# A change to a kernel

A Trainium2 kernel in raw Bass for eight cores. Each change is traced through the code before it is run; then its result is given, and at the end why.

## The inputs

From the reference program:

~~~python
D_MODEL = 1024
BATCH = 1
SEQ = 1024
DEPTH = 1
HEAD_DIM = 64
SWA_Q_HEADS = 8
SWA_KV_HEADS = 2
SWA_GROUP = SWA_Q_HEADS // SWA_KV_HEADS
WINDOW = 128
BLOCK = 128
FOX_HEADS = 8
ROPE_THETA = 10000.0
SWA_Q_W = SWA_Q_HEADS * HEAD_DIM
SWA_KV_W = SWA_KV_HEADS * HEAD_DIM
FOX_W = FOX_HEADS * HEAD_DIM
MIX_WIDTH = SWA_Q_W + FOX_W
IN_PROJ_W = SWA_Q_W + 2 * SWA_KV_W + 3 * FOX_W + FOX_HEADS
PEER_HEADS = 8
PEER_N_KEYS = 128
PEER_N_EXPERTS = PEER_N_KEYS ** 2
PEER_QUERY_DIM = 256
PEER_HALF = PEER_QUERY_DIM // 2
PEER_TOPK = 16
PEER_CHUNK = 128
PLE_DIM = 256
RMS_EPS = 1e-6
kernel_name = "hymba_swa_fox_peer_layer"
_drawn_inputs = setup_inputs
def setup_inputs(seed: int = 0) -> dict:
    key = jax.random.key(seed)
    ks = jax.random.split(key, 20)
    f32 = jnp.float32
    D = D_MODEL
    def nrm(k, shape, scale):
        return jax.random.normal(k, shape, f32) * scale
    def gain(k, shape):
        return 1.0 + 0.02 * jax.random.normal(k, shape, f32)
    return {
        "x": jax.random.normal(ks[0], (BATCH, SEQ, D), f32),
        "p": jax.random.normal(ks[1], (DEPTH, BATCH, SEQ, PLE_DIM), f32),
        "norm_mix_g": gain(ks[2], (DEPTH, D)),
        "w_in": nrm(ks[3], (DEPTH, D, IN_PROJ_W), D ** -0.5),
        "b_forget": jax.random.uniform(ks[4], (DEPTH, FOX_HEADS), f32, 1.0, 4.0),
        "sinks": nrm(ks[5], (DEPTH, SWA_Q_HEADS), 0.5),
        "g_out_a": gain(ks[6], (DEPTH, SWA_Q_W)),
        "g_out_b": gain(ks[7], (DEPTH, FOX_W)),
        "w_out": nrm(ks[8], (DEPTH, MIX_WIDTH, D), MIX_WIDTH ** -0.5),
        "norm_ffn_g": gain(ks[9], (DEPTH, D)),
        "w_query": nrm(ks[10], (DEPTH, D, PEER_HEADS * PEER_QUERY_DIM), D ** -0.5),
        "sub_keys": nrm(ks[11], (DEPTH, 2, PEER_N_KEYS, PEER_HALF), PEER_HALF ** -0.5),
        "expert_u": nrm(ks[12], (DEPTH, PEER_N_EXPERTS, D), D ** -0.5),
        "expert_v": nrm(ks[13], (DEPTH, PEER_N_EXPERTS, D), PEER_HEADS ** -0.5),
        "norm_ple_g": gain(ks[14], (DEPTH, D)),
        "w_ple_gate": nrm(ks[15], (DEPTH, D, D), D ** -0.5),
        "w_ple_proj": nrm(ks[16], (DEPTH, PLE_DIM, D), PLE_DIM ** -0.5),
        "norm_final_g": gain(ks[17], (D,)),
    }
def setup_inputs(seed=0):
    import zlib
    import numpy as np
    out = dict(_drawn_inputs(seed))
    spreads = {}
    factors = {'sinks': 7.428,
     'g_out_a': 10.719,
     'g_out_b': 11.135,
     'norm_ffn_g': 10.625,
     'norm_ple_g': 64.0,
     'norm_final_g': 8.299}
    for name, (base, spread) in spreads.items():
        noise = np.random.default_rng([zlib.crc32(name.encode()), seed]).standard_normal(out[name].shape)
        drawn = base * np.exp(spread * noise) if base else spread * noise
        out[name] = __import__('jax').numpy.asarray(drawn.astype(out[name].dtype))
    for name, factor in factors.items():
        out[name] = (out[name] * factor).astype(out[name].dtype)
    return out
~~~

## The kernel

This version passes the check below. Parts that the changes do not touch are left out, as marked.

~~~python
from contextlib import ExitStack
import numpy as np
import concourse.bass as bass
from concourse import mybir
F32 = mybir.dt.float32
F32R = mybir.dt.float32r
BF16 = mybir.dt.bfloat16
U32 = mybir.dt.uint32
ACT = mybir.ActivationFunctionType
ALU = mybir.AluOpType
AX = mybir.AxisListType
NCORES = 8
P = 128
# ... lines 14 to 16 left out
D = 1024
DC = D // P
HALF = 512
HEAD = 64
SWA_HEADS, SWA_KV, FOX_HEADS = 8, 2, 8
PAIRS = 4
# ... lines 23 to 29 left out
PEER_HEADS, KEYS, TOPK = 8, 128, 16
SEL = PEER_HEADS * TOPK
# ... lines 32 to 36 left out
def spread(ap, at, n):
    shape = list(ap.shape)
    return ap.unsqueeze(at).broadcast_to(shape[:at] + [n] + shape[at:])
def joined(ap):
    return ap.rearrange("p a b -> p (a b)")
class Tools:
    def __init__(self, nc):
        self.nc, self.held = nc, []
    def sem(self, name):
        self.held.append(self.nc.alloc_semaphore(name=name))
        return self.held[-1]
# ... lines 48 to 53 left out
    def sb(self, ctx, name, shape, dt=F32, side="left"):
        return ctx.enter_context(self.nc.sbuf_tensor(name, shape, dt, side=side))
    def ps(self, ctx, name, shape, dt=F32):
        return ctx.enter_context(self.nc.psum_tensor(name, shape, dt))
class Chain:
    def __init__(self, engine, sem):
        self.engine, self.sem, self.n = engine, sem, 0
# ... lines 61 to 64 left out
def three_passes(pe, out, lhs_hi, lhs_lo, rhs_hi, rhs_lo, first=True, last=True):
# ... lines 66 to 68 left out
class Pieces:
    VALUES, QUERIES, KEYS = range(0, DC), range(DC, 2 * DC), range(2 * DC, 2 * DC + PAIRS)
    N = KEYS.stop
    RAW, SLOTS = 5, 3
    def __init__(self, tl, first, ctx, d):
# ... lines 74 to 78 left out
        self.loaded = first.sems("piece_loaded", self.N - 1) + [tl.sem("piece_last_loaded")]
# ... lines 80 to 86 left out
        self.raw = tl.sb(self.raw_ctx, "piece_raw", [P, self.RAW, D], F32, "right")
# ... lines 88 to 109 left out
    def load(self, sp, p):
        if self.RAW <= p < self.N - 1:
            self.wait_split(sp, p - self.RAW)
        sp.dma_start(self.held(p), self.source(p)).then_inc(self.loaded[p], 16)
    def gain_keys(self, pool, p):
        pool.wait_ge(self.loaded[p], 16)
        rows = self.held(p).rearrange("p (k f) -> p k f", k=DC)
        pool.tensor_tensor(rows, rows, spread(self.gain[:], 2, P), ALU.mult).then_inc(self.gained, 1)
    def split_hi(self, act, p):
        act.wait_ge(self.loaded[p], 16)
        if p >= DC + self.SLOTS:
            act.wait_ge(self.used, p - DC - self.SLOTS + 1)
        if p in self.KEYS:
            act.wait_ge(self.gained, p - self.KEYS.start + 1)
            act.copy(self.parts(p)[0], self.held(p)).then_inc(self.hi_ready, 1)
        else:
            act.mul(self.parts(p)[0], self.held(p), self.row_gain(p)).then_inc(self.hi_ready, 1)
    def split_lo(self, engine, p):
        hi, lo = self.parts(p)
        engine.wait_ge(self.hi_ready, p + 1)
        if p in self.KEYS:
            q = engine.tensor_tensor(lo, self.held(p), hi.bitcast(F32), ALU.subtract)
        else:
            q = engine.scalar_tensor_tensor(out=lo, in0=self.held(p), scalar=self.row_gain(p), in1=hi.bitcast(F32),
                                            op0=ALU.mult, op1=ALU.subtract)
        q.then_inc(self.last_lo_ready if p == self.N - 1 else self.lo_ready, 1)
# ... lines 136 to 139 left out
def values_and_queries(nc, tl, d, const, banks, h, v, swa_k, queries, xt_hi, xt_lo, rstd, pieces):
# ... lines 141 to 147 left out
    with ExitStack() as ctx:
# ... lines 149 to 180 left out
        def _(sp):
# ... lines 182 to 208 left out
            sp.dma_start(const["ident"][:], d["ident"][:, :]).then_inc(ident_loaded, 16)
            sp.wait_ge(ident_loaded, 16)
        @block.scalar
        def _(act):
            def hi(i):
                act.wait_ge(xt_loaded[i], 16)
                act.copy(xt_hi[:, :, cols(i)], xt_in[:, i % XT]).then_inc(hi_ready, 1)
# ... lines 216 to 244 left out
            for p in range(EARLY.stop, pieces.KEYS.start + pieces.SLOTS):
                pieces.split_hi(act, p)
        @block.vector
        def _(dve):
            def lo(i):
                dve.wait_ge(hi_ready, i + 1)
                dve.tensor_tensor(xt_lo[:, :, cols(i)], xt_in[:, i % XT], xt_hi[:, :, cols(i)].bitcast(F32),
                                  ALU.subtract).then_inc(lo_ready, 1)
# ... lines 253 to 256 left out
            def keep(i):
# ... lines 258 to 261 left out
                if t >= PREV:
                    dve.tensor_scalar(v[:, t, 0:V_FOX], o[:, 0, 0:V_FOX], rstd[:, t:t + 1], None, ALU.mult)
                    dve.tensor_scalar(swa_k[:, t - PREV, :], o[:, 1, V_PART:V_PART + P], rstd[:, t:t + 1], None, ALU.mult)
                keep_fox_values(dve, v, rstd, t, joined(o)).then_inc(out_read, 1)
            def split(which):
                for p in which:
                    pieces.split_lo(dve, p)
# ... lines 269 to 285 left out
            split(range(EARLY.stop, pieces.KEYS.start))
            dve.wait_ge(pieces.used, DC)
            dve.tensor_scalar(queries[:], joined(out[Q_TURN % OUTS]), rstd[:, OWN:OWN + 1], None, ALU.mult) \
                .then_inc(out_read, 1)
            split(pieces.KEYS[:pieces.SLOTS])
            keep(NB - 2)
        @block.gpsimd
        def _(pool):
# ... lines 294 to 296 left out
            for p in pieces.KEYS[:pieces.SLOTS]:
                pieces.gain_keys(pool, p)
        @block.tensor
        def _(pe):
            def bank_free(turn):
                if turn >= OUTS:
                    pe.wait_ge(out_read, turn - OUTS + 1)
# ... lines 304 to 318 left out
            def own_queries():
                bank_free(Q_TURN)
                for k in range(DC):
                    pieces.wait_split(pe, DC + k)
                    w = pieces.parts(DC + k)
                    for n in range(2):
                        now = slice(n * HALF, (n + 1) * HALF)
                        q = three_passes(pe, out[Q_TURN % OUTS][:, n, :], xt_hi[:, k, cols(0)], xt_lo[:, k, cols(0)],
                                         w[0][:, now], w[1][:, now], k == 0, k == DC - 1)
# ... lines 328 to 338 left out
def keys_and_decay(nc, tl, ctx, d, const, banks, xt_hi, xt_lo, rstd, v, swa_k, queries, pieces, att, scratch):
# ... lines 340 to 352 left out
    z, z_neg, neg_abs, e, soft, low, log_f, after = (
        tl.sb(ctx, f"kd_{n}", [P, NB, FOX_HEADS])
        for n in ("z", "z_neg", "neg_abs", "e", "soft", "low", "log_f", "after"))
# ... lines 356 to 362 left out
    turned = banks["turned"][:].rearrange("p (a c) t -> p a c t", a=2)
# ... lines 364 to 383 left out
    turned_ready = tl.sem("kd_turned_ready")
# ... lines 385 to 392 left out
    def halves(u):
        return slice(u * HEAD, (u + 1) * HEAD)
    def heads_of(kind, part, u, half):
        if kind == SWA:
            return att["swa_q_" + part][halves(half), u * PAIRS:(u + 1) * PAIRS, :]
        return att["fox_q_" + part][halves(half), :, :].rearrange("p (c u) t -> p c u t", u=2)[:, :, u, :]
# ... lines 399 to 405 left out
    def keep_head_lo(dve, c, u):
        k = att["fox_k"][2 * c + u]
        dve.tensor_tensor(k[halves(1 - u), :], keys_f32[halves(u), :], k[halves(u), :].bitcast(F32),
                          ALU.subtract).then_inc(lo_read, 1)
    def keep_head_hi(act, c, u):
        act.copy(att["fox_k"][2 * c + u][halves(u), :], keys_f32[halves(u), :]).then_inc(hi_read, 1)
# ... lines 412 to 418 left out
    def sync(sp):
        pieces.load(sp, pieces.N - 1)
        for to, src in ((bias, d["b_forget"].partition_broadcast(P)), (later, d["later"][:, :]),
# ... lines 422 to 425 left out
            sp.dma_start(to[:], src).then_inc(small_loaded, 16)
        sp.wait_ge(filled, 3)
        sp.wait_ge(parts_ready, 1)
        for rows, n, part in ((att["key_rows"], 0, key_hi), (att["key_rows"], 1, key_lo),
                              (query_rows, 2, query_hi), (query_rows, 3, query_lo)):
            sp.dma_start(rows[n * FOX_HEADS:(n + 1) * FOX_HEADS, :].bitcast(F32), part[:].bitcast(F32)) \
                .then_inc(placed, 16)
        sp.wait_ge(placed, 64)
    def scalar(act):
# ... lines 435 to 446 left out
        act.copy(rstd_row[:, 0:HALF], turned[:, 0].rearrange("p c t -> p (c t)")).then_inc(row_ready, 1)
# ... lines 448 to 450 left out
        act.copy(token_sums[:], total[:, 0, 0:NB * FOX_HEADS]).then_inc(sums_kept, 1)
        act.wait_ge(turned_ready, 1)
        for kind in (FOX, SWA):
            for u in range(2):
                for to in range(2):
                    q = act.mul(heads_of(kind, "hi", u, to), turned[halves(u), kind, :, :], SCALE)
# ... lines 457 to 459 left out
    def gpsimd(pool):
        pool.wait_ge(rstd_split, 1)
        for part, of in ((rstd_diag_hi, rstd_hi), (rstd_diag_lo, rstd_lo)):
            pool.tensor_tensor(part[:], spread(const["ident"][:], 1, NB), spread(of[:].bitcast(F32), 2, P), ALU.mult) \
# ... lines 464 to 468 left out
        pieces.split_lo(pool, pieces.N - 1)
        pool.wait_ge(placed, 64)
        pool.wait_ge(small_loaded, 16 * N_SMALL)
        pool.tensor_tensor(att["fox_rows"][:], spread(query_rows[:].bitcast(F32), 1, FOX_HEADS),
                           spread(head_pick[:], 2, P), ALU.mult).then_inc(masked, 1)
    def vector(dve):
        chain = Chain(dve, step)
        def scale(c):
# ... lines 477 to 479 left out
            dve.tensor_tensor(keys_f32[:], joined(out[c % 2][:]), rstd_row[:], ALU.mult) \
                .then_inc(scaled_ready, 1)
        def rotate(x, heads, block_of, to):
            n = heads * HEAD
            view = x.rearrange("p (g s f) -> p g s f", g=heads, s=2)
            part = partner[:, to, 0:n].rearrange("p (g s f) -> p g s f", g=heads, s=2)
            for s in range(2):
                now = slice(s * HEAD // 2, (s + 1) * HEAD // 2)
                dve.tensor_tensor(part[:, :, s, :], view[:, :, 1 - s, :], spread(sin[:, block_of, now], 1, heads),
                                  ALU.mult)
            chain.step(dve.tensor_tensor(straight[:, to, 0:n].rearrange("p (g f) -> p g f", g=heads),
                                         x.rearrange("p (g f) -> p g f", g=heads),
                                         spread(cos[:, block_of, :], 1, heads), ALU.mult))
            dve.tensor_tensor(x, straight[:, to, 0:n], partner[:, to, 0:n], ALU.add).then_inc(rotated, 1)
        keep_fox_values(dve, v, rstd, VALUES_ORDER[-1], joined(banks["turned"][:]))
        chain.step(dve.tensor_copy(rstd_hi[:], rstd[:]))
        dve.tensor_tensor(rstd_lo[:], rstd[:], rstd_hi[:].bitcast(F32), ALU.subtract).then_inc(rstd_split, 1)
        dve.tensor_copy(att["ident16"][:], const["ident"][:])
        dve.wait_ge(small_loaded, 16 * N_SMALL)
        chain.step(dve.tensor_tensor(z[:], v[:, :, V_FORGET:V_KEEP], spread(bias[:], 1, NB), ALU.add))
        dve.tensor_scalar(low[:], z[:], 0.0, None, ALU.min)
        chain.step(dve.tensor_scalar(z_neg[:], z[:], -1.0, None, ALU.mult))
# ... lines 502 to 504 left out
        chain.step(dve.tensor_tensor(log_f[:], low[:], soft[:], ALU.subtract))
# ... lines 506 to 512 left out
        dve.tensor_copy(rstd_row[:, HALF:T], turned[:, 1].rearrange("p c t -> p (c t)")).then_inc(row_ready, 1)
# ... lines 514 to 519 left out
        dve.tensor_scalar(att["neg_sinks"][:], att["sinks"][:], -1.0, None, ALU.mult)
# ... lines 521 to 524 left out
        chain.step(dve.tensor_tensor(key_lo[:], sums[:], key_hi[:].bitcast(F32), ALU.subtract))
        own = slice(OWN * P, T)
        dve.tensor_scalar(query_hi[:], key_hi[:, own].bitcast(F32), -1.0, None, ALU.mult)
        dve.tensor_scalar(query_lo[:], key_lo[:, own].bitcast(F32), -1.0, None, ALU.mult).then_inc(parts_ready, 1)
        dve.wait_ge(turned_ready, 1)
        for kind in (FOX, SWA):
            dve.wait_ge(q_hi_ready, (FOX, SWA).index(kind) + 1)
            for u in range(2):
                for to in range(2):
                    q = dve.scalar_tensor_tensor(out=heads_of(kind, "lo", u, to), in0=turned[halves(u), kind, :, :],
                                                 scalar=SCALE, in1=heads_of(kind, "hi", u, u).bitcast(F32),
                                                 op0=ALU.mult, op1=ALU.subtract)
# ... lines 537 to 544 left out
        for g in range(2):
            q = dve.tensor_tensor(att["swa_k"][halves(1 - g), g, :], total[halves(g), 0, 0:2 * P],
                                  att["swa_k"][halves(g), g, :].bitcast(F32), ALU.subtract)
        q.then_inc(swa_k_ready, 1)
        scale(3)
    def tensor(pe):
        def keys(c):
            p = pieces.KEYS[c]
# ... lines 553 to 556 left out
            for n in range(2):
                now = slice(n * HALF, (n + 1) * HALF)
                for k in range(DC):
                    rows = slice(k * P, (k + 1) * P)
                    q = three_passes(pe, out[c % 2][:, n, :], w[0][:, rows], w[1][:, rows],
                                     xt_hi[:, k, now], xt_lo[:, k, now], k == 0, k == DC - 1)
# ... lines 563 to 566 left out
        for n in range(2):
            for part in (rstd_diag_hi, rstd_diag_lo):
                q = pe.matmul(turned[:, n].rearrange("p c t -> p (c t)"), ones[:],
                              part[:, n * NB // 2:(n + 1) * NB // 2].rearrange("p b t -> p (b t)"),
                              start=(part is rstd_diag_hi), stop=(part is rstd_diag_lo))
# ... lines 572 to 579 left out
        for c in range(2 * PAIRS):
            q = pe.transpose(turned[:, c // PAIRS, c % PAIRS, :], queries[:, c * P:(c + 1) * P], const["ident"][:])
        q.then_inc(turned_ready, 1)
        pe.wait_ge(sums_kept, 1)
        for t in range(NB):
            q = pe.transpose(total[0:FOX_HEADS, t // (NB // 2), t % (NB // 2) * P:(t % (NB // 2) + 1) * P],
                             token_sums[:, t * FOX_HEADS:(t + 1) * FOX_HEADS], const["ident"][:])
# ... lines 587 to 590 left out
        for b in range(2):
            q = pe.transpose(total[:, 0, b * P:(b + 1) * P], swa_k[:, b, :], const["ident"][:])
# ... lines 593 to 599 left out
def attention(nc, tl, ctx, const, v, att, ready, keep_last, keys_used, banks, mixed, h, w, loaded, norms, ahead):
# ... lines 601 to 613 left out
    turn = banks["turned"]
# ... lines 615 to 617 left out
    scored, max_ready, prob, turned, taken = (
        per_unit(n) for n in ("scored", "max_ready", "prob", "turned", "taken"))
# ... lines 620 to 625 left out
    masks, ident16, ident = att["masks"], att["ident16"], const["ident"]
# ... lines 627 to 630 left out
    act_t, halves = norms["act_t"], [slice(n * HALF, (n + 1) * HALF) for n in range(2)]
    product_of = (banks["wide"], banks["y"])
    OUT = 0
    def turned_at(i):
        return banks["small"][:, 0, i * P:(i + 1) * P] if i < len(EARLY) else turn[:, 2 * (i - len(EARLY)), :]
    def sync(sp):
        sp.wait_ge(*keys_used)
        for to, src, arrived in ahead:
            sp.dma_start(to, src).then_inc(arrived, 16)
        for u in (*FOX, SWA):
            sp.wait_ge(scored[u], PAIRS)
    def vector(dve):
# ... lines 643 to 659 left out
        def take_fox(u, c):
            dve.wait_ge(turned[u], c + 1)
            dve.tensor_copy(fox_turned[:, u, :, :], turn[:]).then_inc(taken[u], 1)
        def take(u, c):
# ... lines 664 to 672 left out
            dve.wait_ge(turned[u], c + 1)
            dve.tensor_copy(swa_turned[:], turn[:].rearrange("p (h b) q -> p h b q", b=4)[:, :, 0:2, :]) \
# ... lines 675 to 677 left out
        for c in range(PAIRS):
# ... lines 679 to 689 left out
            dve.tensor_tensor(mixed[:, fox_at:fox_at + 2 * HEAD].rearrange("p (h d) -> p h d", d=HEAD),
                              o[:, 0:2, :], spread(inv[:, 0:2], 2, HEAD), ALU.mult)
            swa = mixed[:, 0:SWA_HEADS * HEAD].rearrange("p (u c d) -> p u c d", u=2, d=HEAD)
            dve.tensor_tensor(swa[:, :, c, :], o[:, 2:4, :], spread(inv[:, 2:4], 2, HEAD),
                              ALU.mult).then_inc(o_read, 1)
        dve.wait_ge(loaded["row_gains"], 16)
        dve.wait_ge(mixed_turned, 2)
        for i, k in enumerate(LATE[2:]):
            q = dve.tensor_scalar(act_t[:, k, :], turned_at(len(EARLY) + 2 + i), w["row_gains"][:, OUT, k:k + 1], None,
                                  ALU.mult)
# ... lines 700 to 703 left out
        for n in range(2):
            for g in range(2):
                dve.wait_ge(norms["wide_ready"], 2 * n + g + 1)
                q = dve.scalar_tensor_tensor(out=h[:, halves[n]], in0=product_of[g][:, n, :],
                                             scalar=norms["rstd"][:, OUT, g:g + 1], in1=h[:, halves[n]],
                                             op0=ALU.mult, op1=ALU.add)
# ... lines 710 to 712 left out
            q.then_inc(norms["h_ready"], 1)
    def scalar(act):
        for c in range(PAIRS):
            for u in FOX:
                act.wait_ge(max_ready[u], c + 1)
                if c:
                    act.wait_ge(turned[u], c)
# ... lines 720 to 725 left out
            if c:
                act.wait_ge(turned[SWA], c)
# ... lines 728 to 735 left out
        act.wait_ge(loaded["row_gains"], 16)
        for part, chunks in enumerate((EARLY, LATE[:2])):
            act.wait_ge(mixed_turned, part + 1)
            for i, k in enumerate(chunks):
                q = act.mul(act_t[:, k, :], turned_at(len(EARLY) * part + i), w["row_gains"][:, OUT, k:k + 1])
            q.then_inc(act_t_ready[0], 1)
            if part == 0:
# ... lines 743 to 750 left out
    def tensor(pe):
        def score(u, c):
            if c:
                pe.wait_ge(prob[u], c)
            if u == SWA:
                for g in range(2):
                    for part in ("swa_q_hi", "swa_q_lo"):
                        pe.matmul(swa_s[:, g, :], att[part][:, g * PAIRS + c, :], att["swa_k"][:, g, :],
                                  start=(part == "swa_q_hi"), stop=False)
# ... lines 760 to 766 left out
            for n in range(2):
                now = slice(n * HALF, (n + 1) * HALF)
                out = fox_s[u][:, n, :]
                for part in ("fox_q_hi", "fox_q_lo"):
                    pe.matmul(out, att[part][:, head, :], att["fox_k"][head][:, now],
                              start=(part == "fox_q_hi"), stop=False)
# ... lines 773 to 775 left out
                q = pe.matmul(out, att["fox_rows"][:, head, :], att["key_rows"][:, now], start=False, stop=True)
            q.then_inc(scored[u], 1)
        def turn_probs(u, c):
# ... lines 779 to 783 left out
            if u == SWA:
                for g in range(2):
                    for b in range(2):
                        q = pe.transpose(turn[:, 4 * g + b, :], swa_p[:, g, b * P:(b + 1) * P], ident[:])
            else:
                for b in range(NB):
                    q = pe.transpose(turn[:, b, :], fox_p[:, u, b * P:(b + 1) * P], ident[:])
            q.then_inc(turned[u], 1)
# ... lines 792 to 806 left out
        def turn_mixed(part):
            pe.wait_ge(o_read, PAIRS - 1 + part)
            if part == 0:
                pe.wait_ge(prob[SWA], PAIRS)
            for i, k in enumerate((EARLY, LATE)[part]):
                q = pe.transpose(turned_at(len(EARLY) * part + i), mixed[:, k * P:(k + 1) * P], ident[:])
            q.then_inc(mixed_turned, 1)
        def turn_h():
            pe.wait_ge(norms["h_ready"], 1)
            for k in range(DC // 2):
                q = pe.transpose(turn[:, k, :], h[:, k * P:(k + 1) * P], ident[:])
            q.then_inc(norms["turned_ready"], 1)
        def project(k, n):
            g = k // (DC // 2)
            return pe.matmul(product_of[g][:, n, :], act_t[:, k, :], w["out"][:, k, halves[n]],
# ... lines 822 to 841 left out
        pe.wait_ge(loaded["out"], 16)
# ... lines 843 to 853 left out
        for n in range(2):
            for k in LATE:
                q = project(k, n)
                if k in (LATE[1], LATE[3]):
                    q.then_inc(norms["wide_ready"], 1)
                if (k, n) == (LATE[1], 1):
                    turn_h()
    return {"sync": sync, "vector": vector, "scalar": scalar, "tensor": tensor}
def rest(nc, tl, ctx, d, const, h, banks, norms, mixed, ple, w, loaded, stored, out_dram):
    U_RING = 8
    V_RING = PEER_HEADS
# ... lines 865 to 871 stand in the diff
    BY_TENSOR = [j for j in range(SEL) if j not in BY_VECTOR]
    WHOLE_BY_TENSOR = [j for j in WHOLE if j not in BY_VECTOR]
    ident, eps = const["ident"], const["eps"]
    square, ssq, mean, root, rstd, act_t = (norms[n] for n in ("square", "ssq", "mean", "root", "rstd", "act_t"))
    squared, rooted, rstd_ready, wide_ready, projected, h_ready, h_step = (
        norms[n] for n in ("squared", "rooted", "rstd_ready", "wide_ready", "projected", "h_ready", "h_step"))
    projected_first = norms["early"]
    turned, wide, y = (banks[n] for n in ("turned", "wide", "y"))
    scaled = tl.sb(ctx, "scaled", [P, D])
    xn = tl.sb(ctx, "xn", [P, D])
# ... lines 882 to 895 stand in the diff
    top_p = tl.sb(ctx, "top_p", [P, 2, TOPK], U32)
    left = tl.sb(ctx, "left", [P, 2, KEYS])
    pair_sum = tl.sb(ctx, "pair_sum", [P, TOPK, TOPK])
    pair_left = tl.sb(ctx, "pair_left", [P, TOPK * TOPK])
    neg_best = tl.sb(ctx, "neg_best", [P, PEER_HEADS])
    place = tl.sb(ctx, "place", [P, TOPK], U32)
# ... lines 902 to 906 left out
    gate_e = tl.sb(ctx, "gate_e", [P, PEER_HEADS, TOPK])
    gate_sum = tl.sb(ctx, "gate_sum", [P, PEER_HEADS])
    gate_inv = tl.sb(ctx, "gate_inv", [P, PEER_HEADS])
    gate = tl.sb(ctx, "gate", [P, SEL])
    u_rows = tl.sb(ctx, "u_rows", [P, U_RING, D])
    v_rows = w["query"][0][:].rearrange("p c k f -> p c (k f)")
    product = tl.sb(ctx, "product", [P, 2, D], BF16)
    gained = mixed
    dot = tl.sb(ctx, "dot", [P, SEL])
    gelu = tl.sb(ctx, "gelu", [P, SEL])
    coef = tl.sb(ctx, "coef", [P, SEL])
    q_out = [x[:, 0, 0:P] for x in (wide, y)]
# ... lines 919 to 924 stand in the diff
    ple_out = tl.sem("ple_out")
    ple_ready = tl.sem("ple_ready")
    mean_ready = tl.sem("mean_ready")
    scaled_ready = tl.sems("scaled_ready", 2)
    turned_ready = norms["turned_ready"]
    act_t_ready = tl.sems("act_t_ready", 2)
# ... lines 931 to 944 left out
    gelu_ready = tl.sem("gelu_ready")
    coef_ready = tl.sem("coef_ready")
    diag_ready = tl.sem("diag_ready")
    summed = tl.sem("summed")
    sig_ready = tl.sem("sig_ready")
    part_ready = tl.sem("part_ready")
# ... lines 951 to 960 stand in the diff
    SCORE_AFTER[2 * PEER_HEADS - 1] = (2 * PEER_HEADS - 2, 2 * PEER_HEADS - 1)
    def sync(sp):
        sp.dma_start(w["gate"][:], d["w_ple_gate"].rearrange("(k p) d -> p k d", p=P)).then_inc(loaded["ple_gate"], 16)
        def load_query(c):
            sp.dma_start(w["query"][1][:, c], d["w_query"][PEER_HEADS + c]).then_inc(loaded["query"][2 + c // 4], 16)
        for n, c in enumerate(projected_first):
            sp.wait_ge(projected, n + 1)
            load_query(c)
        sp.wait_ge(wide_ready, 4)
        sp.dma_start(iota[:], d["iota"].partition_broadcast(P)).then_inc(iota_loaded, 16)
        for c in range(PEER_HEADS):
# ... lines 972 to 977 left out
    def gpsimd(pool):
# ... lines 979 to 983 left out
        for j in range(SEL + GROUP):
# ... lines 985 to 990 left out
            if j == GROUP:
                pool.wait_ge(q_ready, PEER_HEADS)
# ... lines 993 to 997 left out
        pool.wait_ge(experts_ready, 2 * PEER_HEADS + 1)
# ... lines 999 to 1005 left out
        for n, cols in enumerate(GATE_COLS):
            pool.wait_ge(h_ready, 4 + n + 1)
            pool.tensor_tensor(gained[:, cols], h[:, cols], w["gain_final"][:, cols], ALU.mult).then_inc(gained_ready, 1)
    def scalar(act):
        done = [2]
        def squares(norm, n, src, cols):
            if done[0] >= 2:
                act.wait_ge(squared, done[0] - 1)
            act.activation(square[:, done[0] % 2, 0:cols.stop - cols.start], src[:, cols], ACT.Square,
                           accum_out=ssq[:, norm, n:n + 1]).then_inc(squared, 1)
            done[0] += 1
        def roots(norm):
            act.wait_ge(mean_ready, norm)
            act.activation(root[:, norm, 0:1], mean[:, norm:norm + 1], ACT.Sqrt, scale=1.0 / D,
                           bias=eps[:, 0:1]).then_inc(rooted, 1)
        def take_turned(i):
            act.wait_ge(turned_ready, 2 * (i - 1) + 1)
            for k in range(DC // 2):
                act.mul(act_t[:, k, :], turned[:, k, :], w["row_gains"][:, i, k:k + 1]).then_inc(act_t_ready[0], 1)
        for n in range(2):
            act.wait_ge(h_ready, n + 1)
# ... lines 1027 to 1030 left out
        for i in range(2 * PEER_HEADS):
# ... lines 1032 to 1034 left out
            act.copy(query[:, i % 2, :], q_out[i % 2]).then_inc(query_ready, 1)
            for j in SCORE_AFTER.get(i, ()):
                act.wait_ge(rstd_ready, FFN + 1)
                act.wait_ge(s_ready, j + 1)
                act.mul(scores[:, j // 2, j % 2, :], s_out[j % 2], rstd[:, FFN, 0:1]).then_inc(scores_ready, 1)
# ... lines 1040 to 1043 left out
        def activate(g):
            at = slice(g * GROUP, (g + 1) * GROUP)
            act.wait_ge(dotted, (g + 1) * GROUP)
            act.activation(gelu[:, at], dot[:, at], ACT.Gelu).then_inc(gelu_ready, 1)
        def diagonals(g):
            act.wait_ge(coef_ready, g + 1)
            for n, j in enumerate(BY_TENSOR):
                if j // GROUP == g:
# ... lines 1052 to 1060 stand in the diff
            activate(2 * i)
            diagonals(2 * i)
# ... lines 1063 to 1080 stand in the diff
        act.activation(const["warm"][:, 3:4], eps[:], ACT.Sigmoid)
        act.wait_ge(rstd_ready, PLE_NORM + 1)
        def sigmoid(n):
            act.wait_ge(wide_ready, 4 + n + 1)
            act.activation(xn[:, GATE_COLS[n]], gate_out[n], ACT.Sigmoid,
                           scale=rstd[:, PLE_NORM, 0:1]).then_inc(sig_ready, 1)
        sigmoid(0)
        for n in range(2):
            sigmoid(n + 1)
            act.wait_ge(h_ready, 4 + n + 1)
            squares(LAST, n, h, GATE_COLS[n])
# ... lines 1092 to 1095 left out
        act.mul(scaled[:, halves[1]], gained[:, halves[1]], rstd[:, LAST, 0:1]).then_inc(scaled_ready[1], 1)
    def vector(dve):
# ... lines 1098 to 1106 left out
        def experts(i, first, bits):
            now = slice(first, first + 8)
            n = 1 << bits
            dve.tensor_scalar(digit_u[:, 0, now], place[:, now], bits, None, ALU.logical_shift_right)
            chain.step(dve.tensor_scalar(digit_u[:, 1, now], place[:, now], n - 1, None, ALU.bitwise_and))
            chain.step(dve.tensor_tensor(pick[:, :, now, 0:n], spread(digit_u[:, :, now], 3, n),
                                         spread(spread(iota[:, 0:n], 1, 8), 1, 2), ALU.is_equal))
            chain.step(dve.tensor_tensor(pick[:, :, now, 0:n], pick[:, :, now, 0:n], spread(top_p[:, :, 0:n], 2, 8),
                                         ALU.mult))
            chain.step(dve.tensor_reduce(key[:, :, now], pick[:, :, now, 0:n], AX.X, ALU.add))
            dve.scalar_tensor_tensor(out=expert[:, i * TOPK + first:i * TOPK + first + 8], in0=key[:, 0, now],
                                     scalar=float(KEYS), in1=key[:, 1, now], op0=ALU.mult,
                                     op1=ALU.add).then_inc(experts_ready, 1)
        def choose(i):
            dve.wait_ge(scores_ready, 2 * i + 2)
            s = [scores[:, i, c, :] for c in range(2)]
# ... lines 1123 to 1128 left out
            chain.step(dve.tensor_tensor(few.rearrange("p (a b) -> p a b", a=8), spread(top_v[:, 0, 0:8], 2, 8),
                                         spread(top_v[:, 1, 0:8], 1, 8), ALU.add))
# ... lines 1131 to 1142 left out
            chain.step(dve.tensor_tensor(pair_sum[:], spread(top_v[:, 0, :], 2, TOPK),
                                         spread(top_v[:, 1, :], 1, TOPK), ALU.add))
# ... lines 1145 to 1148 left out
            dve.tensor_scalar(neg_best[:, i:i + 1], best[:, i, 0:1], -1.0, None, ALU.mult).then_inc(best_ready, 1)
        def half_experts():
            dve.wait_ge(experts_ready, 2 * PEER_HEADS)
            for n in range(2):
                q = dve.tensor_scalar(expert_half[:, n, :], expert[:, SEL - TOPK:SEL], 2.0, float(n), ALU.mult, ALU.add)
            q.then_inc(experts_ready, 1)
        def gates(i):
            dve.wait_ge(gate_e_ready, i + 1)
            dve.reciprocal(gate_inv[:, i:i + 1], gate_sum[:, i:i + 1]).then_inc(gate_inv_ready, 1)
            dve.wait_ge(gate_inv_ready, i + 1)
            dve.tensor_scalar(gate[:, i * TOPK:(i + 1) * TOPK], gate_e[:, i, :], gate_inv[:, i:i + 1], None,
                              ALU.mult).then_inc(gate_ready, 1)
        def coefs(g):
            at = slice(g * GROUP, (g + 1) * GROUP)
# ... lines 1163 to 1173 stand in the diff
                              spread(w["row_gains"][:, i, DC // 2:DC], 2, P), ALU.mult).then_inc(act_t_ready[1], 1)
        take_turned(1)
        whole_norm(FFN)
        dve.wait_ge(loaded["gains"], 32)
        dve.wait_ge(h_ready, 2)
        dve.scalar_tensor_tensor(out=xn[:], in0=h[:], scalar=rstd[:, FFN, 0:1], in1=w["gain_ffn"][:],
                                 op0=ALU.mult, op1=ALU.mult).then_inc(xn_ready, 1)
# ... lines 1181 to 1183 left out
        for i in range(PEER_HEADS):
            for k in range(TOPK):
# ... lines 1186 to 1191 left out
                dve.scalar_tensor_tensor(out=product[:, j % 2, :], in0=u_rows[:, j % U_RING, :], scalar=1.0,
                                         in1=xn[:], op0=ALU.mult, op1=ALU.mult,
                                         accum_out=dot[:, j:j + 1]).then_inc(dotted, 1)
                if k == GROUP - 1:
                    if i == 0:
                        choose(1)
                    gates(i)
            if i + 2 < PEER_HEADS:
# ... lines 1200 to 1214 stand in the diff
        def add_row(j, cols):
            return dve.scalar_tensor_tensor(out=h[:, cols], in0=v_rows[:, j % V_RING, cols], scalar=coef[:, j:j + 1],
                                            in1=h[:, cols], op0=ALU.mult, op1=ALU.add)
        def add_sum(n, steps):
            dve.wait_ge(summed, steps)
            return dve.tensor_tensor(h[:, halves[n]], h[:, halves[n]], y[:, n, :], ALU.add)
        for j in BY_VECTOR:
            dve.wait_ge(v_loaded[j % V_RING], 16 * (j // V_RING + 1))
            h_chain.step(add_row(j, slice(0, D) if j in WHOLE else halves[0]))
            if j in WHOLE:
                h_chain.step(add_sum(1, len(WHOLE_BY_TENSOR)))
        for n, j in enumerate(SPLIT):
            dve.wait_ge(v_half_loaded[n], 16)
            if j < SPLIT[-1]:
                h_chain.step(add_row(j, halves[1]))
            else:
# ... lines 1231 to 1239 stand in the diff
            dve.wait_ge(sig_ready, n + 1)
            dve.tensor_tensor(ple[:, cols], ple[:, cols], xn[:, cols], ALU.mult).then_inc(part_ready, 1)
            dve.wait_ge(part_ready, n + 1)
            dve.tensor_tensor(h[:, cols], h[:, cols], ple[:, cols], ALU.add).then_inc(h_ready, 1)
        dve.wait_ge(h_ready, 4 + len(GATE_COLS))
        dve.scalar_tensor_tensor(out=product[:, 0, cols], in0=h[:, cols], scalar=1.0, in1=h[:, cols], op0=ALU.mult,
                                 op1=ALU.mult, accum_out=ssq[:, LAST, 2:3]).then_inc(last_squared, 1)
        dve.wait_ge(last_squared, 1)
        whole_norm(LAST, len(GATE_COLS))
        dve.wait_ge(gained_ready, 2)
        dve.tensor_scalar(scaled[:, halves[0]], gained[:, halves[0]], rstd[:, LAST, 0:1], None, ALU.mult) \
            .then_inc(scaled_ready[0], 1)
    def tensor(pe):
        def turn(n, src):
            for k in range(n * DC // 2, (n + 1) * DC // 2):
                q = pe.transpose(turned[:, k, :], src[:, k * P:(k + 1) * P], ident[:])
            q.then_inc(turned_ready, 1)
        def query_product(i, ks):
            pe.wait_ge(loaded["query"][i // 4], 16 if i < PEER_HEADS else 64)
            for k in ks:
                q = pe.matmul(q_out[i % 2], w["query"][i // PEER_HEADS][:, i % PEER_HEADS, k, :], act_t[:, k, :],
                              start=(k == 0), stop=(k == DC - 1))
            if k == DC - 1:
                q.then_inc(q_ready, 1)
        first, second = range(DC // 2), range(DC // 2, DC)
        for k in first:
            pe.wait_ge(act_t_ready[0], k + 1)
            query_product(0, [k])
        pe.wait_ge(h_ready, 2)
        turn(1, h)
        query_product(1, first)
        pe.wait_ge(act_t_ready[1], 1)
        for i in range(2):
            query_product(i, second)
        pe.wait_ge(loaded["keys"], 16)
        for i in range(1, 2 * PEER_HEADS):
# ... lines 1276 to 1284 left out
        pe.wait_ge(loaded["ple"], 32)
# ... lines 1286 to 1288 left out
                              start=(k == 0), stop=(k == PLE // P - 1))
        q.then_inc(ple_out, 1)
        for i, j in enumerate(BY_TENSOR):
            pe.wait_ge(diag_ready, i + 1)
            pe.wait_ge(v_loaded[j % V_RING], 16 * (j // V_RING + 1))
            for n in range(2) if j in WHOLE else range(1):
# ... lines 1295 to 1328 stand in the diff
        @block.sync
        def _(sp):
            for phase in phases:
                if "sync" in phase:
                    phase["sync"](sp)
        @block.scalar
# ... lines 1335 to 1353 left out
def program(nc, d, out):
    with ExitStack() as top:
        tl = Tools(nc)
        whole = top.enter_context(ExitStack())
        const = {"ident": tl.sb(whole, "ident", [P, P]), "eps": tl.sb(whole, "eps", [P, 1]),
                 "warm": tl.sb(whole, "warm", [P, 5])}
        h = tl.sb(whole, "h", [P, D])
        loaded = {n: nc.alloc_semaphore(name=f"{n}_loaded")
                  for n in ("row_gains", "gains", "ple", "out", "keys", "ple_gate")}
        loaded["query"] = [nc.alloc_semaphore(name=f"query_loaded{n}") for n in range(4)]
        stored = nc.alloc_semaphore(name="stored")
        att_ctx = ExitStack()
        v = tl.sb(att_ctx, "v", [P, NB, V_KEEP])
        acts = ExitStack()
        xt_hi = tl.sb(acts, "xt_hi", [P, DC, T], F32R, "right")
        xt_lo = tl.sb(acts, "xt_lo", [P, DC, T], F32R, "right")
        swa_k = tl.sb(acts, "swa_k_tokens", [P, 2, P], F32, "right")
        queries = tl.sb(acts, "queries", [P, D], F32, "right")
        banks = {n: tl.ps(top, n, shape) for n, shape in (
            ("turned", [P, DC, P]), ("wide", [P, 2, HALF]), ("y", [P, 2, HALF]), ("small", [P, 2, HALF]))}
        first = Tools(nc)
        pieces = Pieces(tl, first, acts, d)
        rstd = tl.sb(att_ctx, "rstd_mix", [P, NB])
        values_and_queries(nc, first, d, const, banks, h, v, swa_k, queries, xt_hi, xt_lo, rstd, pieces)
        first.recycle()
# ... lines 1379 to 1381 left out
        scratch_ctx = ExitStack()
# ... lines 1383 to 1385 left out
        scratch_ctx.close()
        with ExitStack() as after_diag:
# ... lines 1388 to 1404 left out
        keys_ctx = ExitStack()
        keys, ready, keep_last = keys_and_decay(nc, tl, keys_ctx, d, const, banks, xt_hi, xt_lo, rstd, v, swa_k, queries,
                                                   pieces, att, scratch)
        keys_ctx.close()
        acts.close()
        late = top.enter_context(ExitStack())
        mixed = tl.sb(late, "mixed", [P, D], F32, "right")
        ple = tl.sb(late, "ple", [P, D], F32, "right")
        w = {n: tl.sb(late, n, [P, D], F32, "right") for n in ("gain_ffn", "gain_final")}
        w["row_gains"] = tl.sb(late, "row_gains", [P, 3, DC], F32, "right")
        w["ple_proj"] = tl.sb(late, "w_ple_proj", [P, PLE // P, D], F32, "right")
        w["p_t"] = tl.sb(late, "p_t", [P, PLE // P, P], F32, "right")
        w["keys"] = tl.sb(late, "sub_keys", [P, 2, KEYS], F32, "right")
        norms = {n: tl.sb(late, n, shape, dt, "right") for n, shape, dt in (
            ("act_t", [P, DC, P], F32), ("square", [P, 2, HALF], BF16), ("ssq", [P, 4, 3], F32), ("mean", [P, 4], F32),
            ("root", [P, 4, 2], F32), ("rstd", [P, 4, 2], F32))}
        query_a = tl.sb(late, "w_query", [P, PEER_HEADS, DC, P], F32, "right")
        early = ExitStack()
        query_b = tl.sb(early, "w_out_then_query", [P, PEER_HEADS, DC, P], F32, "right")
# ... lines 1424 to 1426 left out
        norms.update({n: tl.sem(n) for n in ("squared", "rooted", "rstd_ready", "wide_ready", "projected", "turned_ready",
                                             "h_ready", "h_step")})
        attend = attention(
            nc, tl, att_ctx, const, v, att, ready, keep_last, (pieces.used, DC + PAIRS), banks, mixed, h, w, loaded, norms,
            [(w["row_gains"][:], d["row_gains"][:, :, :], loaded["row_gains"]),
             (w["out"], d["w_out"].rearrange("(k p) d -> p k d", p=P), loaded["out"]),
             *((w[g][:], d[g].partition_broadcast(P), loaded["gains"]) for g in ("gain_ffn", "gain_final")),
             (w["keys"][:], d["sub_keys"].rearrange("c p k -> p c k"), loaded["keys"]),
             *((query_a[:, 4 * n:4 * n + 4], d["w_query"][4 * n:4 * n + 4].rearrange("c p k f -> p c k f"),
                loaded["query"][n]) for n in range(2)),
             (w["ple_proj"][:], d["w_ple_proj"].rearrange("(k p) d -> p k d", p=P), loaded["ple"]),
# ... lines 1438 to 1444 stand in the diff
        return np.ascontiguousarray(a)
    w_in = np.asarray(i["w_in"])[0]
    swa_k0 = SWA_HEADS * HEAD
    swa_v0 = swa_k0 + SWA_KV * HEAD
    fox_q0 = swa_v0 + SWA_KV * HEAD
    fox_k0 = fox_q0 + FOX_HEADS * HEAD
# ... lines 1451 to 1460 left out
    return {
        "norm_mix_g": contiguous(np.asarray(i["norm_mix_g"])[0].reshape(DC, P).T),
        "row_gains": contiguous(np.stack([np.concatenate([i["g_out_a"][0], i["g_out_b"][0]]), i["norm_ffn_g"][0],
# ... lines 1464 to 1467 left out
        "w_q": contiguous(w_in[:, q_cols].reshape(DC, P, D)),
# ... lines 1469 to 1479 left out
def constants():
    row = np.arange(ROWS)
    return {
        "ident": np.eye(P, dtype=np.float32),
# ... lines 1484 to 1494 left out
    before = np.where((k > q) & (core > 0), 0.0, NEG)
# ... lines 1496 to 1502 left out
def kernel(**inputs):
# ... lines 1504 to 1509 left out
    for core in range(NCORES):
        order = [(core + 1 + t) % NB for t in range(NB)]
        own = slice(core * P, (core + 1) * P)
        x = host["x"][0].reshape(NB, P, D)[order]
        maps.append({**shared, **core_constants(core),
                     "x": np.ascontiguousarray(x.reshape(T, D)),
# ... lines 1516 to 1519 left out
    out = nc.dram_tensor("out", (P, D), F32, kind="ExternalOutput").ap()
    program(nc, dram, out)
    r = _run(nc, [{f"in_{n}": a for n, a in m.items()} for m in maps], core_ids=list(range(NCORES)))
    return np.concatenate([r.results[c]["out"] for c in range(NCORES)], 0).reshape(1, T, D)
~~~

## The check

Each version is built for the chip and then run in the instruction-level simulator with its race detector on. The run must end, and the outputs must be finite and agree with the reference within bounds. A version can fail by a data race, a semaphore race, a deadlock, NaN or inf, wrong values, a read of memory that it has not written, or a refusal by the build. The simulator fills memory that was never written with NaN and refuses most reads of bytes that still belong to an earlier tile.

## Change 1, to the kernel above

~~~diff
--- before.py
+++ after.py
@@ -865,7 +865,6 @@
     GROUP = 8
     GROUPS = SEL // GROUP
     DIAGS = GROUP
-    GATE_SPLIT = {i: (2 * i - 2, 2 * i - 1) for i in range(1, 1 + DC // 2)}
     SPLIT = range(SEL - 7, SEL)
     WHOLE = range(SPLIT.start)
     BY_VECTOR = (SPLIT.start - 1, *SPLIT[1:4:2])
@@ -882,14 +881,9 @@
     choosing = ExitStack()
     scores = tl.sb(choosing, "scores", [P, PEER_HEADS, 2, KEYS])
     choosing.close()
-    act_hi = tl.sb(ctx, "act_hi", [P, DC, P], F32R)
-    act_lo = tl.sb(ctx, "act_lo", [P, DC, P], F32R)
     diag = tl.sb(ctx, "diag", [P, DIAGS, P])
     best = tl.sb(ctx, "best", [P, PEER_HEADS, TOPK])
-    raw = ExitStack()
-    w["gate"] = tl.sb(raw, "w_gate", [P, DC, D])
-    raw.close()
-    w["gate_lo"] = tl.sb(ctx, "w_gate_lo", [P, DC, D], F32R)
+    w["gate"] = tl.sb(ctx, "w_gate", [P, DC, D])
     query = tl.sb(ctx, "query", [P, 2, P])
     iota = tl.sb(ctx, "iota", [P, TOPK])
     top_v = tl.sb(ctx, "top_v", [P, 2, TOPK])
@@ -919,6 +913,7 @@
     s_bank = [banks["small"][:, s, :] for s in range(2)]
     s_out = [b[:, 0:KEYS] for b in s_bank]
     STAY_WARM = 8
+    FIRST, SECOND_BY_SCALAR, SECOND_BY_VECTOR = range(DC // 2), range(DC // 2, DC // 2 + 2), range(DC // 2 + 2, DC)
     GATE_COLS = [slice(0, 3 * P), slice(3 * P, 6 * P), slice(6 * P, D)]
     gate_out = [wide[:, 0, 0:3 * P], wide[:, 1, 0:3 * P], s_bank[0][:, 0:2 * P]]
     iota_loaded = tl.sem("iota_loaded")
@@ -951,10 +946,8 @@
     xn_ready = tl.sem("xn_ready")
     last_squared = tl.sem("last_squared")
     gained_ready = tl.sem("gained_ready")
-    act_hi_ready = tl.sem("act_hi_ready")
-    act_lo_ready = tl.sem("act_lo_ready")
-    gate_hi_ready = tl.sem("gate_hi_ready")
-    gate_lo_ready = tl.sem("gate_lo_ready")
+    gate_act_by_scalar = tl.sem("gate_act_by_scalar")
+    gate_act_by_vector = tl.sem("gate_act_by_vector")
     OUT, FFN, PLE_NORM, LAST = range(4)
     halves = [slice(n * HALF, (n + 1) * HALF) for n in range(2)]
     SCORE_AFTER = {1: (0, 1), **{i: (i - 1,) for i in range(3, 2 * PEER_HEADS)}}
@@ -1052,9 +1045,6 @@
                     if n >= DIAGS:
                         act.wait_ge(summed, n - DIAGS + 1)
                     act.mul(diag[:, n % DIAGS, :], ident[:], coef[:, j:j + 1]).then_inc(diag_ready, 1)
-        def gate_weights_hi(k):
-            act.wait_ge(loaded["ple_gate"], 16)
-            act.mul(w["gate_hi"][:, k, :], w["gate"][:, k, :], w["row_gains"][:, 2, k:k + 1]).then_inc(gate_hi_ready, 1)
         gate_exp(0)
         gate_exp(1)
         for i in range(PEER_HEADS):
@@ -1063,18 +1053,15 @@
             if i == 0:
                 act.wait_ge(ple_out, 1)
                 act.copy(ple[:], joined(wide[:])).then_inc(ple_ready, 1)
-            if i in GATE_SPLIT:
-                for g in GATE_SPLIT[i]:
-                    gate_weights_hi(g)
             activate(2 * i + 1)
             if i + 2 < PEER_HEADS:
                 gate_exp(i + 2)
             diagonals(2 * i + 1)
         act.activation(const["warm"][:, 2:3], eps[:], ACT.Sqrt)
         for n in range(2):
-            now = slice(n * DC // 2, (n + 1) * DC // 2)
             act.wait_ge(turned_ready, 2 + n + 1)
-            act.copy(act_hi[:, now, :], turned[:, now, :]).then_inc(act_hi_ready, 1)
+            for k in (FIRST, SECOND_BY_SCALAR)[n]:
+                act.mul(act_t[:, k, :], turned[:, k, :], w["row_gains"][:, 2, k:k + 1]).then_inc(gate_act_by_scalar, 1)
             act.wait_ge(h_ready, 2 + n + 1)
             squares(PLE_NORM, n, h, halves[n])
         roots(PLE_NORM)
@@ -1163,11 +1150,6 @@
             dve.wait_ge(gelu_ready, g + 1)
             dve.wait_ge(gate_ready, g * GROUP // TOPK + 1)
             dve.tensor_tensor(coef[:, at], gelu[:, at], gate[:, at], ALU.mult).then_inc(coef_ready, 1)
-        def gate_weights_lo(k):
-            dve.wait_ge(gate_hi_ready, k + 1)
-            dve.scalar_tensor_tensor(out=w["gate_lo"][:, k, :], in0=w["gate"][:, k, :],
-                                     scalar=w["row_gains"][:, 2, k:k + 1], in1=w["gate_hi"][:, k, :].bitcast(F32),
-                                     op0=ALU.mult, op1=ALU.subtract).then_inc(gate_lo_ready, 1)
         def take_turned(i):
             dve.wait_ge(turned_ready, 2 * (i - 1) + 2)
             dve.tensor_tensor(act_t[:, DC // 2:DC, :], turned[:, DC // 2:DC, :],
@@ -1200,15 +1182,7 @@
                 choose(i + 2)
             if i + 2 == PEER_HEADS - 1:
                 half_experts()
-            if i in GATE_SPLIT:
-                for g in GATE_SPLIT[i]:
-                    gate_weights_lo(g)
         coefs(GROUPS - 1)
-        def split_lo(n):
-            now = slice(n * DC // 2, (n + 1) * DC // 2)
-            dve.wait_ge(act_hi_ready, n + 1)
-            dve.tensor_tensor(act_lo[:, now, :], turned[:, now, :], act_hi[:, now, :].bitcast(F32),
-                              ALU.subtract).then_inc(act_lo_ready, 1)
         dve.wait_ge(coef_ready, GROUPS)
         h_chain = Chain(dve, h_step)
         h_chain.n = 2
@@ -1231,9 +1205,10 @@
                 add_row(j, halves[1]).then_inc(h_ready, 1)
             if n == 0:
                 add_sum(0, len(BY_TENSOR)).then_inc(h_ready, 1)
-            if n == 2:
-                split_lo(0)
-        split_lo(1)
+        now = slice(SECOND_BY_VECTOR.start, SECOND_BY_VECTOR.stop)
+        dve.wait_ge(turned_ready, 4)
+        dve.tensor_tensor(act_t[:, now, :], turned[:, now, :], spread(w["row_gains"][:, 2, now], 2, P),
+                          ALU.mult).then_inc(gate_act_by_vector, 1)
         whole_norm(PLE_NORM)
         dve.wait_ge(ple_ready, 1)
         for n, cols in enumerate(GATE_COLS):
@@ -1295,34 +1270,27 @@
                 q = pe.matmul(y[:, n, :], diag[:, i % DIAGS, :], v_rows[:, j % V_RING, halves[n]], start=(i == 0),
                               stop=(j == (BY_TENSOR, WHOLE_BY_TENSOR)[n][-1]))
             q.then_inc(summed, 1)
-        pe.wait_ge(gate_lo_ready, DC)
+        pe.wait_ge(loaded["ple_gate"], 16)
         pe.wait_ge(ple_ready, 1)
-        def by_hi(n, ks):
-            for k in ks:
-                for part in ("gate_hi", "gate_lo"):
-                    pe.matmul(gate_out[n], act_hi[:, k, :], w[part][:, k, GATE_COLS[n]],
-                              start=(k == 0 and part == "gate_hi"), stop=False)
-        def by_lo(n, ks):
-            for k in ks:
-                q = pe.matmul(gate_out[n], act_lo[:, k, :], w["gate_hi"][:, k, GATE_COLS[n]],
-                              start=False, stop=(k == DC - 1))
-            return q
+        def gate_product(g, k):
+            return pe.matmul(gate_out[g], act_t[:, k, :], w["gate"][:, k, GATE_COLS[g]],
+                             start=(k == 0), stop=(k == DC - 1))
         pe.wait_ge(h_ready, 3)
         turn(0, h)
         for _ in range(STAY_WARM):
-            pe.matmul(gate_out[-1], w["gate_hi"][:, 0, 0:P], w["gate_hi"][:, 0, GATE_COLS[-1]], start=True, stop=True)
-        pe.wait_ge(act_hi_ready, 1)
-        for g in range(len(GATE_COLS)):
-            by_hi(g, first)
+            pe.matmul(gate_out[-1], w["gate"][:, 0, 0:P], w["gate"][:, 0, GATE_COLS[-1]], start=True, stop=True)
+        for k in FIRST:
+            pe.wait_ge(gate_act_by_scalar, k + 1)
+            for g in range(len(GATE_COLS)):
+                gate_product(g, k)
         pe.wait_ge(h_ready, 4)
         turn(1, h)
-        pe.wait_ge(act_lo_ready, 1)
+        pe.wait_ge(gate_act_by_scalar, len(FIRST) + len(SECOND_BY_SCALAR))
+        pe.wait_ge(gate_act_by_vector, 1)
         for g in range(len(GATE_COLS)):
-            by_lo(g, first)
-        pe.wait_ge(act_lo_ready, 2)
-        for g in range(len(GATE_COLS)):
-            by_hi(g, second)
-            by_lo(g, second).then_inc(wide_ready, 1)
+            for k in range(DC // 2, DC):
+                q = gate_product(g, k)
+            q.then_inc(wide_ready, 1)
     return {"sync": sync, "vector": vector, "scalar": scalar, "gpsimd": gpsimd, "tensor": tensor}
 def in_turn(nc, *phases):
     with nc.Block() as block:
@@ -1438,7 +1406,6 @@
              (w["p_t"][:], d["p_t"].rearrange("(k p) t -> p k t", p=P), loaded["ple"])])
         att_ctx.close()
         early.close()
-        w["gate_hi"] = tl.sb(late, "w_gate_hi", [P, DC, D], F32R, "right")
         in_turn(nc, keys, attend, rest(nc, tl, late, d, const, h, banks, norms, mixed, ple, w, loaded, stored, out))
 def layouts(i):
     def contiguous(a):
~~~

### Trace

1. Hunks in order.
 - 865: drops `GATE_SPLIT`.
 - 882: drops tiles `act_hi` and `act_lo`. `w["gate"]` moves from the closed `raw` stack to `ctx`, and `gate_lo` goes.
 - 919: adds `FIRST` = 0..3, `SECOND_BY_SCALAR` = 4,5 and `SECOND_BY_VECTOR` = 6,7.
 - 951: four semaphores become `gate_act_by_scalar` and `gate_act_by_vector`.
 - 1052, 1063: the scalar engine loses `gate_weights_hi`. Its two `act.copy` into `act_hi` become `act.mul` into `act_t` from PSUM `turned`.
 - 1163, 1200: the vector engine loses `gate_weights_lo` and `split_lo`.
 - 1231: the vector engine multiplies `turned[:, 6:8]` into `act_t`.
 - 1295: the tensor engine runs plain F32 products from `act_t` and `w["gate"]` into `wide` 0, `wide` 1 and `small` 0.
 - 1438: drops `w["gate_hi"]`.

2. Semaphore counts. `act.mul(act_t[:, k, :], ...).then_inc(gate_act_by_scalar, 1)` runs for k = 0,1,2,3, then 4,5, for a total of 6. The tensor engine waits for k+1 = 1, 2, 3, 4, then `len(FIRST) + len(SECOND_BY_SCALAR)` = 6. `gate_act_by_vector` gets 1 and is awaited at 1. Each has one incrementing engine. `turned_ready` is at 2 after the FFN turns. `turn(0, h)` makes 3 and `turn(1, h)` makes 4, matching the scalar waits `2 + n + 1` = 3, 4 and the vector wait 4. No cycle: `turn(1, h)` needs `h_ready` 4 from `add_row`, which the vector engine issues before its wait for 4. The counts close.

3. Removed waits. The `gate_lo_ready` wait covered the weight load, and `pe.wait_ge(loaded["ple_gate"], 16)` replaces it directly. The load is one DMA with increment 16, so the full count means that its data landed. `wide_ready` still gets one increment per g, making 5, 6, 7 after 4, as `sigmoid` expects. This closes.

4. Old readers of `act_t`. Could the scalar engine overwrite k = 0 while a query product still reads it? The scalar engine waits for `turned_ready` 3, set by a transpose that the tensor engine issues after all query products. The Trainium skill, in its TensorE page, states that matmuls start and complete in program order. This closes.

5. Accumulation in the gate products. k = 0 has `start=True` for each g in its own bank: `wide` halves are 2 KiB each, and `s_bank[0]` is another bank. Each bank has only one group open, and the warm matmuls into `gate_out[-1]` precede its k = 0 start. Both operands are F32, with at most 384 output columns. This closes.

6. Operands of the vector multiply. `in0` is `turned[:, 6:8, :]` in PSUM, `in1` is the spread of `row_gains` in SBUF, and the output is in SBUF. Only one tensor is from PSUM, and shapes are [P, 2, P] on all sides. Legal.

7. Banks of `turned`. It is [P, 8, 128] F32, with 512 B per k, so k = 0..3 fill bank 0 and k = 4..7 fill bank 1. After `turned_ready` 4 the scalar engine reads k = 4 and 5 by `act.mul(act_t[:, k, :], turned[:, k, :], ...)`. The vector engine after the same value reads k = 6 and 7. Does anything order these reads? Formerly the vector engine waited for `act_hi_ready` 2. Now it has only `dve.wait_ge(turned_ready, 4)`, and the scalar engine has no wait on the vector multiply before k = 4 and 5. Both cover 128 partitions of bank 1. The Trainium skill's PSUM page says that a ScalarE read beside a VectorE read in one bank and quadrant raises a collision, even at disjoint columns. The attention phase avoids this: its scalar engine takes `turn` indices 0, 2 and its vector engine takes 4, 6. This one stays open as an unordered bank conflict.

8. Placement in SBUF. `scores` is [P, 8, 2, 128] F32 = 8192 B per partition, allocated on `choosing`, which is closed at once, so the next left-side tiles take its bytes. Before the change these were `act_hi` (4096 B) and `act_lo` (4096 B), exactly 8192 B, both used only after the scores were dead.

9. After the change the same 8192 B, counted from the start of `scores`, are taken by:
 - `diag` [P, 8, 128]: 0 to 4096;
 - `best` [P, 8, 16]: 4096 to 4608;
 - `w["gate"]` [P, 8, 1024]: from 4608 on, so its first 3584 B, columns 0..895 of k = 0, lie on `scores`.
 A head of `scores` takes 1024 B, so head 4 starts at 4096 and heads 4 (from its byte 512) to 7 lie under `w["gate"]`.

10. Is the gate load ordered with the score writes? The first line of this phase's `sync` is `sp.dma_start(w["gate"][:], ...)`, with no wait in front in this phase. The scalar engine later runs `act.mul(scores[:, j // 2, j % 2, :], ...)`; j = 9 (head 4, second half) writes at offset 4608, the first bytes of the weights. The one printed wait on `loaded["ple_gate"]` after the change is the tensor engine's, after the expert rows. The printed waits of the score writes are `rstd_ready`, `s_ready` and whatever lines 1032 to 1034 hold. The latter are left out, but before the change the load shared no bytes with `scores`. The DMA write and the ACT write touch the same bytes; their order is not settled here. If the load lands first, scores replace weights; if it lands late, it replaces scores.

11. `best` and `diag` likewise. `choose(0)` starts at `scores_ready` 2 and leaves head 0's results in `best[:, 0]`, at 4096 to 4160. The scalar engine goes on to write `scores[:, 4, 0, :]` at 4096 to 4608 with j = 8. No printed wait orders it after `choose(0)`'s use of `best`. `diagonals(0)` writes `diag` slot 0 onto `scores` head 0, dead by then. Slots 6 and 7 lie on head 3, and `choose(3)` runs at the end of vector trip i = 1. The `best` overlap alone spoils values and is a race.

12. Total space falls: `act_hi`, `act_lo` (8192 B) and `gate_hi` (32768 B) go, and `gate` takes the 32768 B of `gate_lo`. No space fault.

13. Ranking. Met first is the `w["gate"]` load against the score writes, together with `best` against the score writes, both before any gate product. The conflict on bank 1 of `turned` comes near the end and is of the same class. Wrong values, or a refused read of another tile's bytes, would follow from the same overlay, but the unordered writes come first. The forecast is a data race.

Verdict before the run: it fails with a data race (chance of passing: 3 in 100).

### Result

The version failed with a data race.

~~~text
RaceCondition: Single-core race (core 0)
WRITE(w_gate) without proper synchronization with prior op READ(v) which is PE instruction #869, but this WRITE is only synchronized with PE instructions through #860. The current op is SDMA packets on HWDGE queue of SP (qSPDynamicHW) engines 0,1,2,3,4,5,6,7,8,9,10,11,12,13,14,15 (#59 on engine 0).
Prior Instruction I-4208 :  PE Matmult wait:S[at_taken_swa]>=3 out=[dt.float32@small_set+640:[[1024, 128], [1, 64]]] in=[dt.float32@v_set+3888:[[5184, 128], [1, 64]], dt.float32@rstd_row_set+512:[[1024, 128], [1, 128]]] start_tensor_calc=True stop_tensor_calc=False tile_size=(128, 128) tile_position=(0, 0) 
Current Instruction I-897 :  SP DMACopy wait:S[at_scored_swa]>=4 out=[dt.float32@w_gate_set:[[8192, 128], [1024, 8], [1, 1024]]] in=[dt.float32@in_w_ple_gate_set:[[1024, 128], [131072, 8], [1, 1024]]] queue=qSPDynamicHW mode=Copy oob_is_err=True cce_op=AluOpType.bypass single_packet=False ant_dge_precooked=True  update:S[ple_gate_loaded]+=16
~~~

## Trying a fix

The trace missed this pair: it set the load against `scores`, not `v`. The message's write is the SP load of `w_gate`, behind `at_scored_swa` 4; its read is a later PE matmul of `v`, element 3888. `v` spans 5184 elements, 20736 B. Likely `v` and `scaled` both start behind `h`. Then `scores` starts at 8192 and the changed `w["gate"]` at 12800, inside `v`; element 3888 is byte 15552. Formerly `act_hi` and `act_lo` pushed it to 20992, beyond `v`. Scoring's end does not cover products with `v`. The repair must restore those 8192 B. Keeping `scores` allocated on `ctx` does so and also parts it from `diag`, `best` and the weights (steps 9 to 11). Step 7's bank 1 reads are separate: the vector multiply needs a wait for the scalar engine's six.

~~~diff
--- before.py
+++ after.py
@@ -879,7 +879,5 @@
     scaled = tl.sb(ctx, "scaled", [P, D])
     xn = tl.sb(ctx, "xn", [P, D])
-    choosing = ExitStack()
-    scores = tl.sb(choosing, "scores", [P, PEER_HEADS, 2, KEYS])
-    choosing.close()
+    scores = tl.sb(ctx, "scores", [P, PEER_HEADS, 2, KEYS])
     diag = tl.sb(ctx, "diag", [P, DIAGS, P])
     best = tl.sb(ctx, "best", [P, PEER_HEADS, TOPK])
@@ -1208,4 +1206,5 @@
         now = slice(SECOND_BY_VECTOR.start, SECOND_BY_VECTOR.stop)
         dve.wait_ge(turned_ready, 4)
+        dve.wait_ge(gate_act_by_scalar, len(FIRST) + len(SECOND_BY_SCALAR))
         dve.tensor_tensor(act_t[:, now, :], turned[:, now, :], spread(w["row_gains"][:, 2, now], 2, P),
                           ALU.mult).then_inc(gate_act_by_vector, 1)
~~~

`diag`, `best`, `w["gate"]` and every later left tile return to their offsets in the passing kernel, so the load again meets only tiles that its wait covers, and space does not exceed that kernel's. The added wait closes at 6: the scalar engine reaches it after `turned_ready` 4, which needs only `h_ready` 4, already issued by the vector engine. A left-out use of `choosing` or a hidden fault in the plain products remains a small risk. Chance of passing: 90 in 100.

The patched version passed the check.

The passing run bears out that restoring the space ends the reported race. It agrees with the offsets but does not prove them, since their common start rests on left-out lines. "The repair must restore those 8192 B" is too strong: a wait in front of the load for the last products that read `v` would also order the reported pair, though it would leave the overlaps with `scores`. The patch cures the fault and gives up 8192 B that the change had freed. It was not run on a chip. The added wait was not tested alone; it gives up the overlap of the two `turned` reads. "which needs only `h_ready` 4" is false: `turn(1, h)` also follows the `FIRST` products, which need `gate_act_by_scalar` 4.

## Why change 1 failed

A DMA may write bytes of an earlier phase's tile only once a wait, an explicit drain or a barrier covers the engines' last reads and writes of those bytes. After its `ahead` loads the attention `sync` waits only for `sp.wait_ge(scored[u], PAIRS)`, which covers the scores and not the later value matmuls. The same wait stands in the original kernel, where placement beyond `v`, by 256 B if the inferred common start holds, protected it. A chip could be harmed: the Trainium skill's overview calls unsynchronised access to the same memory a real hazard. Not run on a chip.

The trace in hindsight. The outcome was reached by a partly wrong cause: the moved `w["gate"]` and its unguarded DMA are right, but the other party of the reported pair is `v`, not `scores`. Steps 8 to 10 decided it, measuring only from the start of `scores` and never against `v`. Step 13 is false: "Met first is the `w["gate"]` load against the score writes"; the message names a matmul that reads `v`.

The overlaps with `scores` in steps 10 and 11 recount correctly, but their ordering rests partly on left-out lines and no run reported it. The patched version lacks them, since `scores` has bytes of its own. The bank conflict of step 7 was not reported by the failing run either, and the patched version orders that pair by a wait. The results settle neither.

To carry over. When removing tiles from a stacked allocation, recompute where each later tile lands and check that an early-issued DMA's waits, or an explicit drain or a barrier before it, cover the last reads and writes of every earlier tile under its destination, including those of closed phases.
